# A change to a kernel

A Trainium2 kernel in Tile. Each change is traced through the code before it is run; then its result is given, and at the end why.

## The inputs

From the reference program:

~~~python
D_MODEL = 1024
BATCH = 1
SEQ = 512
DEPTH = 2
CTX_LEN = 256
GRID_W = 64
RWKV_HEADS = 8
RWKV_HEAD_DIM = 64
RWKV_W = RWKV_HEADS * RWKV_HEAD_DIM
DECAY_LORA = 64
ICLR_LORA = 64
GATE_LORA = 128
RWKV_COLS = 3 * RWKV_W + DECAY_LORA + ICLR_LORA + GATE_LORA
N_DIR = 2
DIFF_HEADS = 8
DIFF_HEAD_DIM = 32
DIFF_V_DIM = 2 * DIFF_HEAD_DIM
DIFF_QK = DIFF_HEADS * 2 * DIFF_HEAD_DIM
DIFF_W = DIFF_HEADS * DIFF_V_DIM
DIFF_COLS = 2 * DIFF_QK + DIFF_W
IN_COLS = RWKV_COLS + DIFF_COLS
MIX_W = RWKV_W + DIFF_W
D_FF = 4 * D_MODEL
Q_BLOCK = 128
ROPE_BASE = 10000.0
NORM_EPS = 1e-6
LNX_EPS = 64e-5
SUBLN_EPS = 1e-5
kernel_name = "hybrid_rwkv7_diffattn_dit"
_drawn_inputs = setup_inputs
def setup_inputs(seed: int = 0) -> dict:
    key = jax.random.key(seed)
    ks = jax.random.split(key, 32)
    f32 = jnp.float32
    D = D_MODEL
    nrm = lambda k, shape, s: jax.random.normal(k, shape, f32) * s
    return {
        "x": nrm(ks[0], (BATCH, SEQ, D), 1.0),
        "c": nrm(ks[1], (BATCH, D), 1.0),
        "ctx": nrm(ks[2], (BATCH, CTX_LEN, D), 1.0),
        "c_ctx": nrm(ks[3], (D,), 1.0),
        "ada_w": nrm(ks[4], (DEPTH, D, 6 * D), 0.5 * D ** -0.5),
        "ada_b": nrm(ks[5], (DEPTH, 6 * D), 0.02),
        "g_pre_mix": 1.0 + nrm(ks[6], (DEPTH, D), 0.02),
        "g_post_mix": 1.0 + nrm(ks[7], (DEPTH, D), 0.02),
        "g_pre_mlp": 1.0 + nrm(ks[8], (DEPTH, D), 0.02),
        "g_post_mlp": 1.0 + nrm(ks[9], (DEPTH, D), 0.02),
        "w_in": nrm(ks[10], (DEPTH, D, IN_COLS), D ** -0.5),
        "shift_mu": jax.random.uniform(ks[11], (DEPTH, RWKV_COLS), f32),
        "k_k": 0.85 + nrm(ks[12], (DEPTH, RWKV_W), 0.02),
        "k_a": 1.0 + nrm(ks[13], (DEPTH, RWKV_W), 0.02),
        "w0": jax.random.uniform(ks[14], (DEPTH, N_DIR, RWKV_W), f32, -3.0, 0.0),
        "w_b": nrm(ks[15], (DEPTH, N_DIR, DECAY_LORA, RWKV_W), 0.1),
        "a0": nrm(ks[16], (DEPTH, N_DIR, RWKV_W), 0.1),
        "a_b": nrm(ks[17], (DEPTH, N_DIR, ICLR_LORA, RWKV_W), 0.1),
        "g_b": nrm(ks[18], (DEPTH, GATE_LORA, RWKV_W), GATE_LORA ** -0.5),
        "r_k": nrm(ks[19], (DEPTH, RWKV_HEADS, RWKV_HEAD_DIM), 0.1),
        "lnx_g": 1.0 + nrm(ks[20], (DEPTH, RWKV_W), 0.02),
        "lnx_b": nrm(ks[21], (DEPTH, RWKV_W), 0.02),
        "lam_q1": nrm(ks[22], (DEPTH, DIFF_HEAD_DIM), 0.1),
        "lam_k1": nrm(ks[23], (DEPTH, DIFF_HEAD_DIM), 0.1),
        "lam_q2": nrm(ks[24], (DEPTH, DIFF_HEAD_DIM), 0.1),
        "lam_k2": nrm(ks[25], (DEPTH, DIFF_HEAD_DIM), 0.1),
        "subln_g": 1.0 + nrm(ks[26], (DEPTH, DIFF_V_DIM), 0.02),
        "w_out": nrm(ks[27], (DEPTH, MIX_W, D), MIX_W ** -0.5),
        "w_ff1": nrm(ks[28], (DEPTH, D, D_FF), D ** -0.5),
        "w_ff2": nrm(ks[29], (DEPTH, D_FF, D), D_FF ** -0.5),
    }
def setup_inputs(seed=0):
    import zlib
    import numpy as np
    out = dict(_drawn_inputs(seed))
    spreads = {}
    factors = {'g_pre_mix': 5.218,
     'g_post_mix': 6.535,
     'g_pre_mlp': 6.364,
     'g_post_mlp': 6.776,
     'k_k': 64.0,
     'k_a': 37.324,
     'a0': 5.614,
     'lnx_g': 64.0,
     'lnx_b': 64.0,
     'lam_q1': 8.0,
     'lam_k1': 8.0,
     'lam_q2': 46.644,
     'lam_k2': 23.642,
     'subln_g': 61.444}
    for name, (base, spread) in spreads.items():
        noise = np.random.default_rng([zlib.crc32(name.encode()), seed]).standard_normal(out[name].shape)
        drawn = base * np.exp(spread * noise) if base else spread * noise
        out[name] = jnp.asarray(drawn.astype(out[name].dtype))
    for name, factor in factors.items():
        out[name] = (out[name] * factor).astype(out[name].dtype)
    return out
~~~

## The kernel

This version passes the check below. Parts that the changes do not touch are left out, as marked.

~~~python
import math
from contextlib import ExitStack
from itertools import islice
import numpy as np
import concourse.bass as bass
import concourse.tile as tile
from concourse import mybir
F32 = mybir.dt.float32
F32R = mybir.dt.float32r
AF = mybir.ActivationFunctionType
ALU = mybir.AluOpType
AX = mybir.AxisListType
PSUM = bass.MemoryType.PSUM
# ... lines 14 to 16 left out
T = 768
# ... lines 18 to 44 left out
def shape_consts():
# ... lines 46 to 59 left out
    half, w = cc // 16, cc % 16
# ... lines 61 to 135 left out
class K:
    def __init__(self, tc, I, out, dbg=None, stop=None):
        self.tc, self.nc, self.I, self.out = tc, tc.nc, I, out
# ... lines 139 to 141 left out
    def n(self, s):
        self.uid += 1
        return f"{s}_{self.uid}"
    def pool(self, es, name, bufs, space=None, side=None):
        kw = {} if space is None else {"space": space}
        if side is not None:
            kw["side"] = side
        return es.enter_context(self.tc.tile_pool(name=self.n(name), bufs=bufs, reuse_waits="tile", **kw))
    def run(self):
        with ExitStack() as es:
# ... lines 152 to 155 left out
            self.dr = es.enter_context(self.tc.tile_pool(name="dr", bufs=1, space=DRAM))
# ... lines 157 to 161 left out
    def setup(self):
        nc, I = self.nc, self.I
# ... lines 164 to 168 left out
        self.ident, self.bones, self.hsel, self.mf, self.mb = (C(k) for k, _ in CCOLS)
# ... lines 170 to 176 left out
        self.sc = self.cp.tile([128, 8, 32], F32, name="sc")
        nc.gpsimd.memset(self.sc, 0.0)
        nc.vector.tensor_tensor(self.sc[:, :, 0:2], cc, th, ALU.mult)
        self.pc, self.dc, self.nlam, self.mods = [], [], [], {}
# ... lines 181 to 217 left out
    def ada_half(self, l, ch, hf, ps, tag):
        nc = self.nc
        acc = ps.tile([128, 128], F32, name=self.n("adar"), tag=tag, bufs=1 if tag == "a" else 2)
        for kp in range(4):
            raw = self.raw(self.I["ada_w"][l, ch, hf, kp // 2][:, 2 * (kp % 2):2 * (kp % 2) + 2], [128, 2, 512])
            for k in range(2):
                for g in range(4):
                    nc.tensor.matmul(acc[32 * g:32 * g + 32, :], self.sc[:, 2 * kp + k, :],
                                     raw[:, k, g * 128:g * 128 + 128], start=(kp + k == 0), stop=(kp == 3 and k == 1),
                                     skip_group_check=True)
# ... lines 228 to 230 left out
    def ada_cols(self, l, kind, ps, tag="m"):
# ... lines 232 to 237 left out
        for hf in range(2):
            sl = slice(4 * hf, 4 * hf + 4)
            for s in range(2):
                yield from self.ada_half(l, 3 * j + s, hf, ps, tag)
                row = self.rp.tile([128, 128], F32, name=self.n("row"), tag="row")
                nc.scalar.copy(row, self.acc)
                yield
                pt = ps.tile([128, 128], F32, name=self.n("adat"), tag=tag, bufs=1 if tag == "a" else 2)
# ... lines 246 to 261 left out
        for hf in range(2):
# ... lines 263 to 265 left out
            row = self.rp.tile([128, 128], F32, name=self.n("row"), tag="row")
# ... lines 267 to 305 left out
        for _ in gen:
# ... lines 307 to 321 left out
    def norm_T(self, xn, group, mods, hT, pool, ps, toks):
# ... lines 323 to 327 left out
        for kt in range(8):
            pt = ps()
            for j in range(2):
                nc.tensor.transpose(pt[:, j], xn[j][:, kt * 128:kt * 128 + 128], self.ident)
            a, b = Am[:, kt, group:group + 1], Bm[:, kt, group:group + 1]
            h = cut(hh[kt])
            f = pool.tile([128, 2, 128], F32, name=self.n("hf"), tag="hf", bufs=3)
            if kt % 2:
                nc.scalar.activation(f, pt, AF.Identity, scale=a, bias=b)
                nc.gpsimd.tensor_copy(h, f)
            else:
                nc.scalar.activation(h, pt, AF.Identity, scale=a, bias=b)
                nc.vector.tensor_scalar(f, pt, a, b, ALU.mult, ALU.add)
            o = (nc.gpsimd if kt % 2 else nc.vector).tensor_tensor(cut(hl[kt]), f, h.bitcast(F32), ALU.subtract)
        self.normed = o.ins
    def layer(self, l):
        nc, I = self.nc, self.I
        last = l == L - 1
        if l == 0:
# ... lines 347 to 351 left out
            with ExitStack() as es:
# ... lines 353 to 355 left out
                ps = self.pool(es, "n0p", 2, PSUM)
                hh, hl = self.hT
                xT = np_.tile([128, 8, T], F32, name="xT", bufs=1)
                gen = self.ada_cols(0, "mix", ps)
                next(gen)
                for i in range(6):
                    x = xp.tile([128, 1024], F32, name=self.n("x"), tag="x")
                    nc.scalar.dma_start(x, self.xsrc[i])
                    junk = np_.tile([128, 1024], F32, name=self.n("junk"), tag="junk", bufs=3)
# ... lines 365 to 368 left out
                    for hf in range(2):
                        pt = ps.tile([128, 4, 128], F32, name=self.n("pt"), tag="pt")
                        for k in range(4):
                            kt = hf * 4 + k
                            nc.tensor.transpose(pt[:, k, :], junk[:, kt * 128:kt * 128 + 128], self.ident)
                        dst = xT[:, hf * 4:hf * 4 + 4, i * 128:i * 128 + 128]
                        if hf == 0:
                            nc.scalar.copy(dst, pt)
                        else:
                            nc.vector.tensor_copy(dst, pt)
                Am, Bm = self.mods[(0, "mix")]
                for q in gen:
                    if q is None:
                        continue
                    for kt in range(4 * q, 4 * q + 4):
                        f = np_.tile([128, T], F32, name=self.n("hf"), tag="hf", bufs=2)
                        for g, sl in ((1, slice(0, 256)), (0, slice(256, 768))):
# ... lines 386 to 409 left out
    def phase_wr(self, l, last):
        nc, tc, I = self.nc, self.tc, self.I
# ... lines 412 to 418 left out
        qd = [[dr.tile([128, T], F32, name=f"qd{l}_{j}_{s}") for s in range(2)] for j in range(8)]
        LAT, CTX, ALL = slice(256, 768), slice(0, 256), slice(0, 768)
        i0 = 2 if last else 0
        esl, esr, esp = ExitStack(), ExitStack(), ExitStack()
        wpw = [self.pool(esl, "wp", 1) for _ in range(2)]
        zp = self.pool(esl, "zp", 2)
        z1p = self.pool(esl, "z1p", 1)
        pm = self.pool(esl, "pm", 2, PSUM)
# ... lines 427 to 430 left out
        p1 = self.pool(esr, "p1", 2, PSUM, side="right")
        psc = self.pool(esr, "psc", 2, PSUM, side="right")
# ... lines 433 to 446 left out
        def unit(shape, products, evac):
# ... lines 448 to 455 left out
            pend.append(lambda: evac(ps))
        def big(pairs, n):
            step = 6 if n == 512 else 12
            def products(ps):
                yield from ((1.3 for _ in self.mm3(ps, pairs, step)))
# ... lines 461 to 475 left out
        def qk_post(j, raw, wc):
            def rot(ps):
                nc.tensor.matmul(ps, perm, raw[:, LAT], start=True, stop=True)
            def evac(ps):
# ... lines 480 to 492 left out
                pend.append(split)
            return lambda: unit([128, 512], small(rot, 0.9), evac)
        def qk_evac(j, sl, wc, box):
            def evac(ps):
                if not box:
                    box.append(zp.tile([128, T], F32, name=self.n("qraw"), tag="qraw"))
                nc.scalar.activation(box[0][:, sl], ps, AF.Copy, scale=32.0 ** -0.5 if j < 4 else 1.0)
                if sl is LAT:
                    posts.append((clock[0], qk_post(j, box[0], wc)))
            return evac
        def sums_post(q, sq, sl):
            def mm(ps):
                nc.tensor.matmul(ps, self.hsel[:, q * 8:q * 8 + 8], sq[:, sl], start=True, stop=True)
            def evac(ps):
                if q == 0 and sl is CTX:
                    sums.append(z1p.tile([8, T], F32, name=self.n("ssum"), tag="ssum"))
# ... lines 509 to 512 left out
                if q == 3 and sl is LAT:
                    posts.append((clock[0] + 1, rnorm_post))
            return lambda: unit([8, sl.stop - sl.start], small(mm, 0.9 if sl is LAT else 0.45), evac)
        sums = []
        def rnorm_post():
            def mm(ps):
                for i in range(6):
                    nc.tensor.transpose(ps[:, i, :], sums[0][:, i * 128:i * 128 + 128], self.ident[0:8, 0:8])
            def evac(ps):
                rn = self.sm.tile([128, 48], F32, name=self.n("rn"), tag="rn", bufs=1)
# ... lines 523 to 525 left out
                for q in range(4):
                    box = []
                    for g in range(2):
                        posts.append((clock[0] + 1 + q // 2, kk_post(q, g, r6, box)))
            yield from unit([128, 6, 8], small(mm, 0.3), evac)
        def kk_post(q, g, r6, box):
            n3 = 4 if g == 0 else 2
            sl = slice(g * 512, g * 512 + n3 * 128)
            def mm(ps):
# ... lines 535 to 540 left out
                for i in range(n3):
                    ti = g * 4 + i
                    nc.tensor.transpose(ps[:, i * 128:i * 128 + 128], box[0][:, ti * 128:ti * 128 + 128], self.ident)
# ... lines 544 to 549 left out
        def vt_post(q, g, zr, box):
            n3 = 4 if g == 0 else 2
            def mm(ps):
                if g == 0:
                    box.append(zp.tile([128, T], F32, name=self.n("vs"), tag="qraw"))
                for i in range(n3):
                    ti = g * 4 + i
                    nc.tensor.transpose(ps[:, i * 128:i * 128 + 128], zr[:, ti * 128:ti * 128 + 128], self.ident)
            def evac(ps):
                vs = box[0]
                nc.scalar.copy(vs[:, g * 512:g * 512 + n3 * 128], ps)
# ... lines 561 to 565 left out
        def gate_post(q, sl, zr, box, rg):
            def mm(ps):
                if sl is LAT:
                    box.append(zp.tile([128, T], F32, name=self.n("gs"), tag="qraw"))
                nc.tensor.matmul(ps, gb[:, q * 128:q * 128 + 128], zr[:, sl], start=True, stop=True)
            def evac(ps):
                nc.scalar.copy(box[0][:, sl], ps)
# ... lines 573 to 575 left out
        def rw_evac(j, sl, wc, box):
# ... lines 577 to 579 left out
            def evac(ps):
# ... lines 581 to 585 left out
                nc.scalar.copy(z[:, a:b], ps)
                nc.scalar.activation(zr[:, sl], ps, AF.Identity, scale=mu1)
                nc.gpsimd.tensor_tensor(s[:, sl], z[:, a - 1:b - 1], z[:, a + 1:b + 1], ALU.add)
                if sl is LAT:
                    pend.append(finish)
            def finish():
# ... lines 592 to 599 left out
                if 4 <= j < 8:
                    sq = zp.tile([128, T], F32, name=self.n("sq"), tag="zs")
                    nc.scalar.activation(sq, zr, AF.Square, scale=self.P(l, "kk")[:, j - 4:j - 3])
                    for x in (CTX, LAT):
                        posts.append((now, sums_post(j - 4, sq, x)))
                if 8 <= j < 12:
                    b2 = []
                    for g in range(2):
                        posts.append((now, vt_post(j - 8, g, zr, b2)))
                if j == 13:
                    nc.scalar.activation(zr[:, rg], zr[:, rg], AF.Tanh, scale=0.5)
                    nc.vector.tensor_scalar(zr[:, rg], zr[:, rg], 0.5, 0.5, ALU.mult, ALU.add)
                    for q in range(4):
                        b2 = []
                        for x in ((LAT,) if last else (LAT, CTX)):
                            posts.append((now, gate_post(q, x, zr, b2, rg)))
            return evac
        def stream(order):
            loads = (r for p in order for r in self.halves(I["w_in"][l, p], [128, 8, 256]))
            ring = [next(loads) for _ in range(3)]
            def feed():
                for _ in range(2):
# ... lines 622 to 624 left out
            for n, p in enumerate(order):
                wh, wl = w
                nxt = lambda: self.split_w(None, [128, 8, 256], feed(), wpw[(n + 1) % 2])
                if p >= 11:
# ... lines 629 to 636 left out
                    for i, b in turns:
                        tk = slice(i * 128, i * 128 + 128)
                        cs = slice((p - 11 + b) * 256, (p - 11 + b) * 256 + 256)
# ... lines 640 to 644 left out
                        yield from unit([128, 256], big([(hh[k][:, tk], hl[k][:, tk], wb[0][:, k, :], wb[1][:, k, :])
                                                         for k in range(8)], 256),
                                        lambda ps, i=i, cs=cs: nc.scalar.copy(vn[:, i, cs], ps))
# ... lines 648 to 650 left out
                else:
                    for c in range(2):
                        cs = slice(c * 128, c * 128 + 128)
# ... lines 654 to 675 left out
        def stacks(h):
            j, o = h // 2, (h % 2) * 64
            qs = st.tile([128, 2, T], F32R, name=self.n("qs"), tag="qs")
            ks = st.tile([128, 2, T], F32R, name=self.n("ks"), tag="ks")
            rg = LAT if last else ALL
            for b in range(4):
                nc.gpsimd.dma_start(qs[32 * b:32 * b + 32, :, rg],
                                    qd[j][b // 2][o:o + 64, rg].rearrange("(h p) t -> p h t", p=32))
                nc.gpsimd.dma_start(ks[32 * b:32 * b + 32, :, :],
                                    qd[4 + j][b % 2][o:o + 64, :].rearrange("(h p) t -> p h t", p=32))
            return qs, ks
        def stA(h, i, qs, ks):
            nk = 2 if i < 2 else 6
            tk = slice(i * 128, i * 128 + 128)
            e = []
            ls = self.sm.tile([128, 2], F32, name=self.n("ll"), tag="ll")
            for br in range(2):
                sc = psc.tile([128, nk * 128], F32, name=self.n("sc"), tag="sc")
                for k0 in range(0, nk * 128, 512):
                    k1 = min(k0 + 512, nk * 128)
                    nc.tensor.matmul(sc[:, k0:k1], qs[:, br, tk], ks[:, br, k0:k1], start=True, stop=True)
                nm = self.sm.tile([128, 1], F32, name=self.n("nm"), tag="nm")
                nc.vector.tensor_reduce(nm, sc, AX.X, ALU.max, negate=True)
                ee = ep.tile([128, nk * 128], F32, name=self.n("e"), tag=f"e{br}")
                nc.scalar.activation(ee, sc, AF.Exp, bias=nm, accum_out=ls[:, br:br + 1])
                e.append(ee)
            return h, i, nk, e, ls
        def stB(s):
# ... lines 704 to 710 left out
            for k0 in range(0, nk, 4):
                k1 = min(k0 + 4, nk)
                pt = p1.tile([128, (k1 - k0) * 128], F32, name=self.n("ptr"), tag="tr")
                for k in range(k0, k1):
                    nc.tensor.transpose(pt[:, (k - k0) * 128:(k - k0) * 128 + 128],
                                        e[0][:, k * 128:k * 128 + 128], self.ident)
                if k0 == 0:
                    nc.scalar.copy(pT[:, k0 * 128:k1 * 128], pt)
                else:
                    nc.vector.tensor_copy(pT[:, k0 * 128:k1 * 128], pt)
            return h, i, nk, pT, ri
        ots = {}
        def stC(s):
            h, i, nk, pT, ri = s
            if h // 2 not in ots:
                ots[h // 2] = ap.tile([128, 6, 128], F32, name=self.n("ot"), tag="ot", bufs=2)
# ... lines 727 to 732 left out
        def subln(j):
# ... lines 734 to 738 left out
            nc.vector.tensor_reduce(s8, sq.rearrange("p i (h c) -> p (i h) c", h=2), AX.X, ALU.add)
# ... lines 740 to 746 left out
            for k0 in range(0, nt, 4):
                k1 = min(k0 + 4, nt)
                pt = p1.tile([128, (k1 - k0) * 128], F32, name=self.n("otp"), tag="tr")
                for k in range(k0, k1):
                    nc.tensor.transpose(pt[:, (k - k0) * 128:(k - k0) * 128 + 128], o[:, k, :], self.ident)
                nc.scalar.activation(oT[:, k0 * 128:k1 * 128], pt, AF.Identity, scale=self.Q(l, "subs"))
# ... lines 753 to 761 left out
        per = FILLS[l]
        sk = {0: stacks(0)}
        sa, sb, sn = [], [], Fill()
        for n in range(len(items) + 2):
# ... lines 766 to 772 left out
            if n < len(items):
# ... lines 774 to 779 left out
                sa.append(stA(h, i, *sk[h]))
# ... lines 781 to 788 left out
            if sa and n > 0 and (n < len(items) and len(sa) > 1 or n >= len(items)):
                sb.append(stB(sa.pop(0)))
# ... lines 791 to 818 left out
    def recurrence(self, l, last, es, side):
        nc, tc, I, dr = self.nc, self.tc, self.I, self.dr
# ... lines 821 to 823 left out
        setp = [self.pool(es, "sets", 1) for _ in range(4)]
        one = self.pool(es, "one", 1)
        pms = [self.pool(es, "pmr", 1, PSUM) for _ in range(2)]
        def bank(shape):
            p = pms.pop(0)
            pms.append(p)
            return p.tile(shape, F32, name=self.n("pb"), tag="m")
        late = {}
        wab = pwp.tile([128, 2, 512], F32, name=self.n("wab"))
        nc.sync.dma_start(wab, I["wab"][l].rearrange("d p c -> p d c"))
        ltz = [tp.tile([128, 2, 128], F32, name=self.n("ltz")) for _ in range(2)]
        for z in ltz:
            nc.gpsimd.memset(z, 0.0)
# ... lines 837 to 845 stand in the diff
        def tau(n, d):
            return n if d == 0 else (1, 0, 5, 4, 3, 2)[n]
        def prep_a(n, d, pp):
            need_y = not (last and n < 2)
            tok = slice(tau(n, d) * 128, tau(n, d) * 128 + 128)
            lt = ltz[d]
            if pp == 0:
                for a in range(2):
                    ps = slice(64 * a, 64 * a + 64)
                    nc.sync.dma_start(lt[ps, a, :], self.zd[16, ps, tok])
            ld = tp.tile([128, 6, 128], F32, name=self.n("ld"), tag="ld", bufs=3)
            j0 = 0 if need_y else 2
            nc.sync.dma_start(ld[:, j0:6, :], self.zd[3 * pp + j0:3 * pp + 6, :, tok].rearrange("j p t -> p j t"))
            pw = bank([128, 2, 2, 128])
            for p in range(2):
                cs = slice((pp + p) * 128, (pp + p) * 128 + 128)
                nc.tensor.matmul(pw[:, p, :, :], wab[:, d, cs], lt, start=True, stop=True, skip_group_check=True)
            th = tp.tile([128, 2, 128], F32, name=self.n("th"), tag="th", bufs=2)
            ta = tp.tile([128, 2, 128], F32, name=self.n("ta"), tag="ta", bufs=2)
# ... lines 865 to 872 left out
        def prep_b(n, d, pp, ld, th, ta):
            need_y = not (last and n < 2)
            if pp == 0:
                i = (2 * n + d) % 6
                if i not in kept:
                    kept[i] = setp[i].tile([128, 4096], F32, name=self.n("S"), tag="S")
                S = kept[i]
                dcv = one.tile([128, 8], F32, name=self.n("dc"), tag=f"dc{d}", bufs=3)
                sets[(n, d)] = (S[:, 0:1024].rearrange("p (u t) -> p u t", u=8),
                                S[:, 1024:2048].rearrange("p (u t) -> p u t", u=8),
                                S[:, 2048:4096].rearrange("p (u h t) -> p u h t", u=8, h=2), dcv)
            KR, BN, G, dcv = sets[(n, d)]
            msk = self.mf if d == 0 else self.mb
            nn = 128 if need_y else 64
# ... lines 887 to 890 left out
            us = slice(2 * pp, 2 * pp + 4)
            r, k, kk = (ld[:, 2 * a:2 * a + 2, :] for a in range(3))
            sg = tp.tile([128, 4, 65], F32, name=self.n("sg"), tag="sg", bufs=2)
            nc.gpsimd.memset(sg[:, :, 0:1] if d == 0 else sg[:, :, 64:65], 0.0)
            nc.gpsimd.tensor_scalar(sg[:, :, off:off + 64], v4(th), 0.5, 0.5, ALU.mult, ALU.add)
            cs = tp.tile([128, 4, 65], F32, name=self.n("cs"), tag="cs", bufs=2)
# ... lines 897 to 901 left out
            ex = tp.tile([128, 4, 65], F32, name=self.n("ex"), tag="ex", bufs=2)
            nc.scalar.activation(ex, cs, AF.Exp, scale=-EM)
            xi = tp.tile([128, 4, 65], F32, name=self.n("xi"), tag="sg", bufs=2)[:, :, 0:64]
# ... lines 905 to 912 left out
            BK = tp.tile([128, 4, 128], F32, name=self.n("BK"), tag="BK", bufs=2)
            nc.vector.tensor_tensor(rv(BK[:, :, 0:64]), b3(v4(ta)), b3(xi), ALU.mult)
            nc.vector.tensor_tensor(BK[:, :, 64:128], v4(m1), xi, ALU.mult)
            nc.gpsimd.tensor_tensor(rv(KR[:, us, 0:64]), b3(v4(kk)), b3(ex[:, :, 1 - off:65 - off]), ALU.mult)
            if need_y:
                nc.gpsimd.tensor_tensor(KR[:, us, 64:128], v4(r), ex[:, :, off:off + 64], ALU.mult)
            nc.gpsimd.tensor_copy(dcv[:, us], ex[:, :, 64 if d == 0 else 0])
            yield
            for hf in range(2):
                hs = slice(hf * 64, hf * 64 + 64)
                pgt = bank([128, 4, 128])
                for u in range(4):
                    nc.tensor.matmul(pgt[:, u, 0:nn], BK[hs, u, :], KR[hs, 2 * pp + u, 0:nn],
                                     start=True, stop=True, skip_group_check=True)
                nc.vector.tensor_tensor(G[:, us, hf, 0:nn], pgt[:, :, 0:nn],
                                        msk[:, 0:nn].unsqueeze(1).to_broadcast([128, 4, nn]), ALU.mult)
            yield
            pt = bank([128, 512])
            for u in range(4):
                nc.tensor.transpose(pt[:, u * 128:u * 128 + 128], BK[:, u, :], self.ident)
            nc.scalar.copy(BN[:, us, :].rearrange("p u t -> p (u t)"), pt)
# ... lines 934 to 936 left out
        def preps():
            todo = [(n, d, pp) for n in range(6) for d in range(2) for pp in (0, 2)]
            nxt = prep_a(*todo[0])
            for i, it in enumerate(todo):
# ... lines 941 to 945 left out
                if it[1:] == (1, 2):
                    ready.append(it[0])
# ... lines 948 to 953 left out
        def relay(n, d):
            if n not in das:
                das[n] = dr.tile([64, 1024], F32, name=self.n("da"))
            G = sets[(n, d)][2]
            for bl in range(2):
                bs = slice(32 * bl, 32 * bl + 32)
                nc.sync.dma_start(das[n][base(d, bl), :].rearrange("u (s t) -> s u t", s=32),
                                  G[bs, :, :, bs].rearrange("s u h t -> s (u h) t"))
        def base(d, bl):
            b = (bl + d) % 2 * 32 + d * 16
            return slice(b, b + 16)
# ... lines 965 to 977 left out
        def inv(n):
            N = iv.tile([128, 32, 32], F32, name=self.n("N"), tag="N", bufs=2)
            W = iv.tile([128, 16, 32], F32, name=self.n("W"), tag="W", bufs=2)
            da = das[n].rearrange("u (i r t) -> u i r t", r=2, t=32)
            for par in range(2):
                ps = slice(64 * par, 64 * par + 64)
# ... lines 984 to 993 left out
            nc.scalar.copy(R, W.rearrange("p s t -> p t s"))
# ... lines 995 to 1002 left out
            for d in range(2):
                for bl in range(2):
                    bs = slice(32 * bl, 32 * bl + 32)
# ... lines 1006 to 1011 left out
        def merge(n):
            TT = tts.pop(n)
            Gs = [sets[(n, d)][2].rearrange("s u h t -> s (u h) t") for d in range(2)]
            a, e = slice(0, 32), slice(32, 64)
# ... lines 1016 to 1018 left out
            for u in range(16):
                nc.tensor.matmul(zps[e, u, :], Gs[0][a, u, 32:64], TT[a, u, :],
                                 start=True, stop=True, skip_group_check=True)
                nc.tensor.matmul(zps[a, u, :], Gs[1][e, u, 0:32], TT[e, u, :],
                                 start=True, stop=True, skip_group_check=True)
            nc.scalar.copy(Z.rearrange("p u (i r) -> p u r i", r=2), zps.rearrange("p u (r i) -> p u r i", r=2))
            nps = get([64, 16, 32])
            for u in range(16):
                nc.tensor.matmul(nps[a, u, :], Z[e, u, :], Gs[0][e, u, 32:64],
                                 start=True, stop=True, skip_group_check=True)
                nc.tensor.matmul(nps[e, u, :], Z[a, u, :], Gs[1][a, u, 0:32],
                                 start=True, stop=True, skip_group_check=True)
            nc.vector.tensor_copy(Gs[0][a, :, 32:64], nps[a])
            nc.scalar.copy(Gs[1][e, :, 0:32], nps[e])
# ... lines 1033 to 1039 stand in the diff
                t0 = tau(n, d) * 128 + q * 64
                uv = uvp.tile([128, 8, 64], F32, name=self.n("uv"), tag=f"uv{d}", bufs=2)
# ... lines 1042 to 1068 stand in the diff
            if not final:
# ... lines 1070 to 1108 stand in the diff
        def finish(ti):
            Yt = ytiles[ti][0]
            tok = slice(ti * 128, ti * 128 + 128)
            if "Y" in self.dbg and l == self.dbg.get("layer", 0):
                nc.sync.dma_start(self.dbg["Y"][tok, :], Yt)
            if ti < 2:
                rk = fp.tile([128, 2, 4, 128], F32, name=self.n("frk"), tag="frk")
                v = fp.tile([128, 4, 128], F32, name=self.n("fv"), tag="fv")
                sq = fp.tile([128, 512], F32, name=self.n("ysq"), tag="ysq")
            else:
                if not spare:
                    S = kept[3].rearrange("p (a c) -> p a c", a=2)
                    spare.extend([S[:, 0], S[:, 1]])
# ... lines 1122 to 1129 left out
            y3 = Yt.rearrange("p (h c) -> p h c", h=8)
            s8 = self.sm.tile([128, 8], F32, name=self.n("y8"), tag="y8")
            nc.vector.tensor_reduce(s8, y3, AX.X, ALU.add)
# ... lines 1133 to 1135 left out
            nc.scalar.activation(sq, Yt, AF.Square)
            v8 = self.sm.tile([128, 8], F32, name=self.n("v8"), tag="v8")
            nc.vector.tensor_reduce(v8, sq.rearrange("p (h c) -> p h c", h=8), AX.X, ALU.add)
            rs = self.rstd(v8, 64.0, 64e-5, 8)
            nc.vector.tensor_tensor(y3, y3, rs.unsqueeze(2).to_broadcast([128, 8, 64]), ALU.mult)
            yield
            nc.gpsimd.tensor_tensor(r, r, k, ALU.mult)
            nc.gpsimd.tensor_tensor(r, r, self.P(l, "rk").rearrange("p (q c) -> p q c", q=2).unsqueeze(3).to_broadcast([128, 2, 2, 128]), ALU.mult)
            pb = bank([128, 4, 128])
            nc.tensor.matmul(pb.rearrange("p j t -> p (j t)"), self.bones, r, start=True, stop=True)
            nc.vector.tensor_tensor(v, pb, v, ALU.mult)
            gt = rk[:, 0]
            nc.sync.dma_start(gt, self.gd[:, :, tok].rearrange("j p t -> p j t"))
# ... lines 1149 to 1155 stand in the diff
                                     bias=self.P(l, "lnb")[:, p:p + 1])
            nc.gpsimd.tensor_tensor(o1, o1, v, ALU.add)
            nc.vector.tensor_tensor(o1, o1, gt, ALU.mult)
            nc.sync.dma_start(self.od[0:4, :, tok].rearrange("j p t -> p j t"), o1)
            yield
        def prologue():
            while 1 not in ready:
                yield next(prepg)
# ... lines 1164 to 1180 stand in the diff
            for kd, how in kinds:
                ada.add((self.ada_rows if how == "rows" else self.ada_cols)(l, kd, pa, "a"))
            if l == 0:
                ada.add(self.ada_cols(1, "mix", pa, "a"))
            work = Fill()
            prep_until(1)
            for n in range(6):
                if n == 0:
                    merge(0)
                    merge(1)
                elif n < 5:
                    self.now(inv(n + 1))
                for j in range(2):
                    nst = 0
                    for _ in step(n, j):
# ... lines 1196 to 1200 left out
                        for _ in range(4):
                            if n < 4 and n + 2 not in ready:
                                next(prepg)
                if n < 4:
                    prep_until(n + 2)
                while done:
                    work.add(finish(done.pop(0)))
            work.drain()
            ada.drain()
            if l == self.dbg.get("layer", 0) and "orT" in self.dbg:
# ... lines 1211 to 1217 stand in the diff
        nc = self.nc
        junk = junk()
        ss = self.sm.tile([128, 1], F32, name=self.n("ss"), tag="ss")
        nc.scalar.activation(junk, ob, AF.Square, accum_out=ss)
        r = self.rstd(ss, 1024.0, 1e-6, 1)
        nc.vector.scalar_tensor_tensor(ob, ob, r, Gb, ALU.mult, ALU.mult)
        nc.vector.tensor_tensor(x, x, ob, ALU.add)
    def load_gb(self, l, kind, pool):
        Gb = pool.tile([128, 2, 1024], F32, name=self.n("Gb"))
        gd = self.mods[(l, kind, "row")]
# ... lines 1228 to 1230 left out
    def phase_o(self, l, last):
        nc, tc, I, dr = self.nc, self.tc, self.I, self.dr
        pairs = ([] if last else [(0, 1)]) + [(3, 4), (2, 5)]
        tiles = [i for p in pairs for i in p]
        self.fes = ExitStack()
        self.wus = [self.pool(self.fes, "wu", 1, side="right") for _ in range(2)]
        self.hT = hh, hl = self.new_hT()
        with ExitStack() as es:
            olp = self.pool(es, "ol", 3)
            W = [self.w_tiles([128, 8, 256], self.pool(es, "wp", 1)) for _ in range(4)]
            op = self.pool(es, "op", 1)
            t2 = self.pool(es, "ot2", 1)
            ppt = self.pool(es, "ppt", 2, PSUM)
            pm = [self.pool(es, "pmo", 1, PSUM) for _ in range(4)]
            units = 0
            pt = lambda: ppt.tile([128, 2, 128], F32, name=self.n("pt"), tag="pt")
            junk = lambda: t2.tile([128, 1024], F32, name=self.n("junk"), tag="junk")
            def part(kg, i):
                o = olp.tile([128, 4, 128], F32, name=self.n("ol"), tag="ol")
                tk = slice(i * 128, i * 128 + 128)
# ... lines 1251 to 1265 left out
            self.xm = [dr.tile([128, 1024], F32, name=f"xm{l}_{i}") for i in range(6)]
            order = [4, 5, 6, 7, 0, 1, 2, 3]
            for pair in pairs:
                xs = []
                for i in pair:
                    tk = slice(i * 128, i * 128 + 128)
                    ob = op.tile([128, 1024], F32, name=self.n("ob"), tag="ob", bufs=4)
                    for pc in range(4):
# ... lines 1274 to 1278 left out
                        nc.scalar.copy(ob[:, pc * 256:pc * 256 + 256], pv)
                    x = t2.tile([128, 1024], F32, name=self.n("x"), tag="x", bufs=4)
# ... lines 1281 to 1285 left out
                    xs.append(ob)
                self.norm_T(xs, 1 if pair[0] < 2 else 0, self.mods[(l, "mlp")], self.hT, t2, pt,
# ... lines 1288 to 1291 left out
    def phase_f(self, l, last):
        nc, tc, I, dr = self.nc, self.tc, self.I, self.dr
# ... lines 1294 to 1300 left out
        H = [slice((i0 + nt * a) * 128, (i0 + nt * a) * 128 + W) for a in range(2)]
        HS = [slice(0, W), slice(W, 2 * W)]
        add, sub = ALU.add, ALU.subtract
        with ExitStack() as es:
            sp = self.pool(es, "fs", 1)
            sq = [sp.tile([128, 2 * W], F32, name=self.n("fs")) for _ in range(4)]
            ssp = self.pool(es, "fss", 2)
            fap = [self.pool(es, "fa", 1) for _ in range(4 if last else 2)]
            wus = self.wus + [self.pool(es, "wu", 1) for _ in range(4 if last else 1)]
# ... lines 1310 to 1312 left out
            acc = [None] * i0 + [op.tile([128, 1024], F32, name=self.n("acc")) for _ in range(i0, 6)]
            U2 = [op.tile([128, 512], F32, name=self.n("fu")) for _ in range(nt)]
            pm2 = self.pool(es, "pmg", 4, PSUM)
            pm = self.pool(es, "pmf", 4, PSUM)
# ... lines 1317 to 1326 left out
            def unit(src, m, pool=None):
                if pool is None:
                    pool = wus.pop(0)
                    wus.append(pool)
# ... lines 1331 to 1366 left out
            def weights():
                while len(ready) < ahead:
                    ready.append(next(coming, None))
# ... lines 1370 to 1376 left out
            def ff1_plain(extra):
                ws = []
                def piece(pc):
                    while len(ws) <= pc:
                        ws.append([])
                        for k in range(2):
                            n = 2 * len(ws) - 2 + k
                            ws[-1].append(unit(load(n % 3, lines(k, len(ws) - 1, 0)), 4, extra if n == 3 else None))
                    return ws[pc]
                for i, j in groups:
                    for c in range(4):
                        w = piece(c // 2)
                        cs = slice(c % 2 * 128, c % 2 * 128 + 128)
# ... lines 1390 to 1396 left out
            def ff1(b):
                for c in range(4):
                    if c % 2 == 0:
                        w = [weights(), weights()]
                    cs = slice(c % 2 * 128, c % 2 * 128 + 128)
                    for t0, t1 in ((i0 * 128, i0 * 128 + 512),) + (() if last else ((512, T),)):
                        p = bank(t1 - t0)
                        self.now(self.mm3(p, [(w[k // 4][0][:, k % 4, cs], w[k // 4][1][:, k % 4, cs],
                                               hh[k][:, t0:t1], hl[k][:, t0:t1]) for k in range(8)]))
                        square(sq[c][:, t0 - i0 * 128:t1 - i0 * 128], p)
            xs = [dr.tile([128, 1024], F32, name=f"xs{l}_{i}") for i in range(6)]
            def split_s(x, pool=None):
                if pool is None:
                    pool = fap.pop(0)
                    fap.append(pool)
# ... lines 1412 to 1420 left out
            def ff2(b):
# ... lines 1422 to 1426 left out
                def times(a, w, old=None, pool=pm2):
                    res = []
                    for i in range(nt):
                        tk = slice(i * 128, i * 128 + 128)
                        p = old[i] if old else bank(512, pool)
                        self.now(self.mm3(p, [(a[0][:, k, tk], a[1][:, k, tk], w[0][:, k, :], w[1][:, k, :])
                                              for k in range(2)], start=old is None))
                        res.append(p)
                    return res
                def gather(dst, ps, fresh=False):
                    for d, p in zip(dst, ps):
                        if b == 0 and fresh:
                            nc.scalar.copy(d, p)
                        else:
                            nc.vector.tensor_tensor(d, p, d, add)
                t0, t1 = acc[i0:i0 + nt], acc[i0 + nt:]
                C11, Z, Q, V = ([t[:, o:o + 512] for t in ts] for ts in (t0, t1) for o in (0, 512))
# ... lines 1444 to 1446 left out
                X = times(a11, weights())
                gather(U2, X, True)
                times(a12, weights(), X)
                gather(C11, X, True)
# ... lines 1451 to 1454 left out
                Y = times(s3, weights())
                gather(V, Y, True)
                times(a22, weights(), Y)
                gather(Q, Y, True)
# ... lines 1459 to 1461 left out
                Y = times(s1, weights())
                gather(V, Y)
                times(split_s(S4), weights(), Y)
                gather(Z, Y, True)
# ... lines 1466 to 1469 left out
            def end(pe, pools):
# ... lines 1471 to 1474 left out
                wide = lambda tag, bufs: pe.tile([128, 1024], F32, name=self.n(tag), tag=tag, bufs=bufs)
                Gb = []
                for a in range(2):
                    Gb.append(wide("gb", 2))
# ... lines 1479 to 1487 left out
                for i in range(i0, 6):
                    a, tk = (i - i0) // nt, slice((i - i0) % nt * 128, (i - i0) % nt * 128 + 128)
# ... lines 1490 to 1500 left out
                    else:
                        nc.sync.dma_start(xs[i], x)
# ... lines 1503 to 1520 left out
            self.xsrc = xs
# ... lines 1522 to 1527 left out
    I = {k: nc.dram_tensor("in_" + k, v.shape, mybir.dt.from_np(v.dtype), kind="ExternalInput").ap()
         for k, v in A.items()}
# ... lines 1530 to 1534 left out
~~~

## The check

Each version is built for the chip and then run in the instruction-level simulator with its race detector on. The run must end, and the outputs must be finite and agree with the reference within bounds. A version can fail by a data race, a semaphore race, a deadlock, NaN or inf, wrong values, a read of memory that it has not written, or a refusal by the build. The simulator fills memory that was never written with NaN and refuses most reads of bytes that still belong to an earlier tile. Tile gives a tile its slot at its first write; tiles of one tag take their slots in the order in which the code first writes them, while other ready work may be reordered; a deadlock over slots is found when the kernel is built.

## Change 1, to the kernel above

~~~diff
--- before.py
+++ after.py
@@ -837,9 +837,8 @@
         scm = tp.tile([128, 260], F32, name=self.n("scm"))
         nc.gpsimd.memset(scm, 1.0)
         nc.gpsimd.memset(scm[:, 0:260:65], 0.0)
-        sbd = one.tile([128, 2, 4, 128], F32, name=self.n("sbd"))
-        nc.gpsimd.memset(sbd, 0.0)
-        sc = [one.tile([128, 4, 64], F32, name=self.n("sc")) for _ in range(2)]
+        state = lambda d: one.tile([128, 4, 64], F32, name=self.n("sc"), tag=f"sc{d}", bufs=2)
+        sc = [state(d) for d in range(2)]
         for s in sc:
             nc.gpsimd.memset(s, 0.0)
         ytiles, sets, kept, das = {}, {}, {}, {}
@@ -1033,7 +1032,6 @@
         def step(n, j):
             need_y = not (last and n < 2)
             final = n == 5 and j == 1
-            mw = 128 if need_y else 64
             S = []
             for d in range(2):
                 q = j if d == 0 else 1 - j
@@ -1042,27 +1040,31 @@
                 ld = nc.sync.dma_start(uv[64:128], self.vnd[t0:t0 + 64, :].rearrange("t (h c) -> t h c", h=8))
                 self.gate = ld
                 KR, BN, G, dcv = sets[(n, d)]
-                S.append(dict(q=q, t0=t0, uv=uv, KR=KR, BN=BN, G=G, dc=dcv))
+                S.append(dict(q=q, t0=t0, uv=uv, KR=KR, BN=BN, G=G, dc=dcv, old=sc[d]))
+            half = lambda h: slice((h % 2) * 64, (h % 2) * 64 + 64)
+            odd_first = [h + 1 - 2 * (h % 2) for h in range(8)]
+            def from_state(out, s, c0):
+                for h in odd_first:
+                    hs = half(h)
+                    nc.tensor.matmul(out[hs, h // 2, :], s["KR"][hs, h - h % 2 + s["q"], c0:c0 + 64], s["old"][hs, h // 2, :],
+                                     start=False, stop=False, skip_group_check=True)
             for d in range(2):
                 s = S[d]
-                q = s["q"]
-                X = s["X"] = px[d].tile([128, 512], F32, name=self.n("X"), tag=f"X{d}")
-                for h in range(8):
-                    w = mw if h == 0 else 64
-                    nc.tensor.matmul(X[0:w, h * 64:h * 64 + 64], s["G"][64:128, h - h % 2 + q, h % 2, 0:w],
-                                     s["uv"][64:128, h, :], start=(h == 0), stop=False, skip_group_check=True)
-                for p in range(4):
-                    nc.tensor.matmul(X[0:mw, p * 128:p * 128 + 128], s["KR"][:, 2 * p + q, 0:mw], sbd[:, d, p, :],
-                                     start=False, stop=False, skip_group_check=True)
+                X = s["X"] = px[d].tile([128, 2, 4, 64], F32, name=self.n("X"), tag=f"X{d}")
+                for h in odd_first:
+                    nc.tensor.matmul(X[half(h), 0, h // 2, :], s["G"][64:128, h - h % 2 + s["q"], h % 2, 0:64],
+                                     s["uv"][64:128, h, :], start=(h < 2), stop=False, skip_group_check=True)
+                from_state(X[:, 0], s, 0)
                 xs = s["xs"] = xsd[d]
-                nc.scalar.mul(xs[0:64], X[0:64, :], -1.0)
+                for hf in range(2):
+                    nc.scalar.mul(xs[0:64, hf], X[hf * 64:hf * 64 + 64, 0], -1.0)
                 yield
             for d in range(2):
                 s = S[d]
-                up = us[:, d]
+                up = s["X"][:, 1]
                 for h in range(8):
-                    nc.tensor.matmul(up[(h % 2) * 64:(h % 2) * 64 + 64, h // 2, :], s["G"][:, h - h % 2 + s["q"], h % 2, 0:64],
-                                     s["xs"][:, h * 64:h * 64 + 64], start=True, stop=True, skip_group_check=True)
+                    nc.tensor.matmul(up[half(h), h // 2, :], s["G"][:, h - h % 2 + s["q"], h % 2, 0:64],
+                                     s["xs"][:, h % 2, h // 2, :], start=True, stop=True, skip_group_check=True)
                 for hf in range(2):
                     nc.scalar.copy(s["uv"][0:64, hf:8:2, :], up[hf * 64:hf * 64 + 64])
                 yield
@@ -1070,39 +1072,35 @@
                 for d in range(2):
                     s = S[d]
                     q = s["q"]
-                    sp = us[:, d]
+                    sp = s["X"][:, 1]
                     for h in range(8):
-                        hs = slice((h % 2) * 64, (h % 2) * 64 + 64)
-                        nc.tensor.matmul(sp[hs, h // 2, :], s["BN"][:, h - h % 2 + q, hs], s["uv"][:, h, :],
+                        nc.tensor.matmul(sp[half(h), h // 2, :], s["BN"][:, h - h % 2 + q, half(h)], s["uv"][:, h, :],
                                          start=True, stop=True, skip_group_check=True)
                     tt = uvp.tile([128, 4, 64], F32, name=self.n("st"), tag="st")
-                    nc.vector.tensor_tensor(tt, sp, sc[d], ALU.add)
+                    nc.vector.tensor_tensor(tt, sp, s["old"], ALU.add)
                     dcv = s["dc"][:, q:8:2].unsqueeze(2).to_broadcast([128, 4, 64])
+                    sc[d] = state(d)
                     nc.vector.tensor_tensor(sc[d], tt, dcv, ALU.mult)
-                    for hf in range(2):
-                        hs = slice(hf * 64, hf * 64 + 64)
-                        nc.scalar.copy(sbd[hs, d, :, hs], sc[d][hs])
                     yield
             if need_y:
                 for d in range(2):
                     s = S[d]
-                    X = s["X"]
+                    Y = yp.tile([128, 4, 64], F32, name=self.n("Yb"), tag="Yb")
                     for h in range(8):
-                        ks = slice(0, 64 if h == 0 else 128)
-                        nc.tensor.matmul(X[64:128, h * 64:h * 64 + 64],
-                                         s["G"][ks, h - h % 2 + s["q"], h % 2, 64:128],
-                                         s["uv"][ks, h, :], start=False, stop=(h == 7), skip_group_check=True)
+                        nc.tensor.matmul(Y[half(h), h // 2, :], s["G"][:, h - h % 2 + s["q"], h % 2, 64:128],
+                                         s["uv"][:, h, :], start=(h < 2), stop=False, skip_group_check=True)
+                    from_state(Y, s, 64)
                     ti, hp = s["t0"] // 128, (s["t0"] // 64) % 2
                     if ti not in ytiles:
                         ytiles[ti] = [fp.tile([128, 512], F32, name=self.n("Y"), tag="Y", bufs=4), {}]
                     Yt, seen = ytiles[ti]
-                    yo = Yt[hp * 64:hp * 64 + 64, :]
+                    yo = Yt[:, hp * 256:hp * 256 + 256].rearrange("p (j c) -> p j c", j=4)
                     if hp not in seen:
                         seen[hp] = 1
-                        nc.scalar.copy(yo, X[64:128, :])
+                        nc.scalar.copy(yo, Y)
                     else:
                         seen[hp] = 2
-                        nc.vector.tensor_tensor(yo, X[64:128, :], yo, ALU.add)
+                        nc.vector.tensor_tensor(yo, Y, yo, ALU.add)
                     if len(seen) == 2 and min(seen.values()) == 2:
                         done.append(ti)
                     yield
@@ -1149,7 +1147,12 @@
             yield
             pt = bank([128, 4, 128])
             for p in range(4):
-                nc.tensor.transpose(pt[:, p, :], Yt[:, p * 128:p * 128 + 128], self.ident)
+                for hp in range(2):
+                    for hf in range(2):
+                        hs = slice(hf * 64, hf * 64 + 64)
+                        c0 = hp * 256 + p * 64
+                        nc.tensor.matmul(pt[hs, p, hp * 64:hp * 64 + 64], Yt[hs, c0:c0 + 64], self.ident[hs, hs],
+                                         start=True, stop=True, skip_group_check=True)
             o1 = sq.rearrange("p (j t) -> p j t", j=4)
             for p in range(4):
                 nc.scalar.activation(o1[:, p, :], pt[:, p, :], AF.Identity, scale=self.P(l, "lng")[:, p:p + 1],
@@ -1164,17 +1167,17 @@
             yield from inv(0)
             yield from inv(1)
         def rest():
-            nonlocal uvp, fp, px, us, xsd
+            nonlocal uvp, fp, px, yp, xsd
             side.drain()
             setp.extend([self.pool(es, "sets", 1) for _ in range(2)])
             uvp = self.pool(es, "uvp", 2)
-            xsd = [uvp.tile([128, 512], F32, name=self.n("xs"), bufs=1) for _ in range(2)]
+            xsd = [uvp.tile([128, 2, 4, 64], F32, name=self.n("xs"), bufs=1) for _ in range(2)]
             for x in xsd:
                 nc.gpsimd.memset(x[64:128], 0.0)
             fp = self.pool(es, "fp", 1)
             pg, pa, *px = (self.pool(es, "pg", 1, PSUM) for _ in range(4))
             late["pg"] = lambda shape: pg.tile(shape, F32, name=self.n("pg"), tag="g")
-            us = self.pool(es, "pus", 1, PSUM).tile([128, 2, 4, 64], F32, name=self.n("us"))
+            yp = self.pool(es, "pyb", 1, PSUM)
             pms.append(self.pool(es, "pmr", 1, PSUM))
             ada = Fill()
             kinds = (("mix", "rows"), ("mlp", "cols"), ("mlp", "rows"))
@@ -1211,7 +1214,7 @@
                 for j in range(4):
                     nc.sync.dma_start(self.dbg["orT"][j], self.od[j])
         done, spare = [], []
-        uvp = fp = px = us = xsd = None
+        uvp = fp = px = yp = xsd = None
         side.add(prologue())
         return rest
     def post_norm(self, ob, Gb, x, junk):
~~~

### Trace

1. The hunks, in order.
- Hunk 1: removes `sbd` and its memset; `sc[d]` becomes a two-slot tile with tag `sc{d}`.
- Hunk 2: removes `mw`.
- Hunk 3: stores `old=sc[d]`. `X` becomes `[128, 2, 4, 64]` in `px[d]`, and the heads go to partition halves in `odd_first` order. `from_state` adds K=64 matmuls, the negation is split in two, and `up` moves to `X[:, 1]`.
- Hunk 4: `sp` moves to `X[:, 1]`; a new state tile is made per step; `Y` is a new PSUM tile with tag `Yb`; `yo` becomes a column slice of `Yt`.
- Hunk 5: 4 transposes into `pt` become 16 matmuls of size 64×64.
- Hunk 6: `xsd` is reshaped; PSUM pool `pus` is replaced by `pyb`.
- Hunk 7: renames `us` to `yp`.

2. Space. `X` takes 2·4·64·4 = 2048 bytes, one bank as before. `Y` takes 1024 bytes, padded to one bank, and `us` held one bank, so the PSUM count is unchanged. In SBUF `sbd` frees 4096 bytes and the extra state slots add 2·1024.

3. State slots. Tile A of tag `sc0` is memset at setup. At (n=0, j=0) `old` is A and the new tile B takes the second slot. At (0,1) `old` is B, and new tile C needs A's slot. A's last reader is `from_state(Y, s, 64)` of step (0,0), traced before C's write, so no cycle forms. Middle steps alternate the same way. At (5,1) `final` makes no tile, and `old` is the one from (5,0). `Y` reads `s["old"]`, the state before the update, as the old `KR`·`sbd` product did. `Yb` has one slot; each `Y` is read by its copy or add before the next is written.

4. Written-bits of `X[:, 0]`. `odd_first` = [1,0,3,2,5,4,7,6].
- h=1 has `start` and writes partitions 64:128, columns 0:64; h=0 has `start` and writes partitions 0:64.
- The Trainium skill's page "PSUM — Partial Sum Buffer" says a first matmul clears the bits of the whole bank over the quadrants it writes, and keeps the data. So h=1 clears quadrants 2–3 and h=0 clears quadrants 0–1.
- h=3..6 find clear bits in columns 64:256 and overwrite. `from_state` finds them set and adds.

`up` and `sp` use `start=True` in columns 256:512. That clears bits only, after `X[:, 0]` has finished accumulating. `Y` follows the same pattern with h=0, 1 first.

5. Layout. Head h lands at `X[half(h), 0, h//2]`. The line `xs[0:64, hf] = -X[hf*64:…, 0]` moves it to `xs[:, h%2, h//2]`, which the `up` matmul reads. Rows 64:128 of `xs` are covered by `memset(x[64:128], 0.0)`. The old block-diagonal `sbd` selected `KR[hs]`·`sc[hs]`, which `from_state` now computes directly. The old `ks` cut for h=0 existed because the 128-wide first matmul already held rows 64:128; with a separate `Y`, full K is right for every head. In `Yt`, partition is (hf, token) and column is (hp, p, c). The reduction `(h c), h=8` still groups 64 channels of one head for one token. The matmul `Yt[hs, c0:c0+64].T @ ident[hs, hs]` gives channel by token at `pt[hs, p, hp*64:]`, the old layout. Lines 1133–1135 and 1122–1129 are left out. The printed arithmetic agrees.

6. Row tiles in `X`. Every G matmul reads `G[64:128]` and `uv[64:128]`, so it is K=64 on row tile 64. In `from_state`, odd h reads partitions 64:128 (row tile 64) and even h reads 0:64 (row tile 0). The d=0 sequence into one bank:
- G: h=1 (row 64, out 64:128), h=0 (row 64, out 0:64), …, h=7 (row 64, out 64:128), h=6 (row 64, out 0:64).
- `from_state`: h=1 (row 64, out 64:128), h=0 (row 0, out 0:64), h=3 (row 64, out 64:128), h=2 (row 0, out 0:64), and so on.

Quadrants 2–3 see row tile 64 only. Quadrants 0–1 are written by row tile 64 (G, even h) and then by row tile 0 (`from_state`, even h). Both are 64×64 tiles. From-state h=0 also accumulates onto the very bytes that G h=0 wrote.

7. Is anything between G h=6 and from-state h=0 an ordering? Only from-state h=1 stands between them, on row tile 64 and the other column tile, which `odd_first` puts there. The Trainium skill's page "TensorE: Matmul & The Clock Gate" says tiled matmuls start and end in program order but overlap, with starts about 4 ns apart. So one intervening matmul on another tile does not make G h=6 finish before from-state h=0 begins. Tile gives two TensorE instructions queue order only and puts no semaphore between writes from different row tiles of one tile. The PSUM page states that writes from different row tiles of one tiling mode into one bank and quadrant collide, and that software must separate them. The old code followed the K=64 G matmuls with K=128 matmuls over the full array, so it never had two 64-row tiles in this bank. The pair is new, and it is met at n=0, j=0, d=0.

8. Other row-tile places.
- Within `from_state`, row tile 0 always writes quadrants 0–1 and row tile 64 writes quadrants 2–3. They share a bank but not a quadrant, so they do not collide under the bank-by-quadrant rule; a rule by whole bank would flag them as well.
- `pt` in `finish` has the same diagonal pattern, hf=0 to hs 0:64 and hf=1 to 64:128.
- `Y` has K=128 matmuls followed by diagonal K=64 ones, a different tiling mode.
- `up` comes after the ScalarE `xs` writes through its operand, so a semaphore separates it from `from_state`.

9. Cross-engine use of `X`'s bank. The `scalar.mul` reads, the `up` writes, the `scalar.copy` reads, the `sp` writes and the vector add are all on one tile, and Tile serializes same-bank pairs of two engines within a tensor. The next step's `X` waits for the release in the one-buffer pool. Operands: `tensor_tensor(tt, sp, old)` and `tensor_tensor(yo, Y, yo)` each have one PSUM input and start at partition 0. Matmul lhsT and rhs start partitions match in every new call. The removed `scalar.copy` into `sbd` ordered only reads of `sbd`, and the new reads of `old` get their own waits.

10. Weighing. Slots, space, written-bits and layout close. `stop` is never set on the `Y` group, but the last flag has no effect on the bits. The open fault is step 7: row tiles 64 and 0 write quadrants 0–1 of `X`'s bank with queue order only, on every step from the first. It comes before any output exists. The uncertainty is whether the detector counts the intervening from-state h=1 matmul as separation. The forecast is a PSUM bank conflict reported as a data race.

Verdict before the run: it fails with a data race (chance of passing: 40 in 100).

### Result

The version failed with a data race.

~~~text
PsumBankConflict: PSUM bank conflict (core 0): PE WRITE(X_1214_5297) and the earlier PE WRITE(X_1214_5297) both use PSUM bank 4, partitions 0-31, and nothing orders them: the earlier instruction is PE instruction #2420 and engine PE is only synchronized with PE instructions through #2378. PSUM collision: two Tensor Engine matmuls from different row tiles (stationary operands at SBUF partitions 64 and 0, tiling mode 64x64) write the same PSUM bank quadrant (partitions 0-63 and 0-63) without ordering. The PE array runs different row tiles of one tiling mode concurrently; on trn2 this is NRT error 1004 (PSUM_COLLISION) at 4 or more fp32 columns per matmul and silently wrong sums at 1-2 columns.
Prior Instruction I-5305 :  PE Matmult out=[dt.float32@X_1214_5297_set+192:[[512, 64], [1, 64]]] in=[dt.float32@uv_1212_5293_set+33152:[[512, 64], [1, 64]], dt.float32@S_732_3656_set+265728:[[4096, 64], [1, 64]]] start_tensor_calc=False stop_tensor_calc=False tile_size=(64, 64) tile_position=(64, 0) 
Current Instruction I-5307 :  PE Matmult out=[dt.float32@X_1214_5297_set:[[512, 64], [1, 64]]] in=[dt.float32@sc_714_3609_set:[[256, 64], [1, 64]], dt.float32@S_732_3656_set:[[4096, 64], [1, 64]]] start_tensor_calc=False stop_tensor_calc=False tile_size=(64, 64) tile_position=(0, 0) 
~~~

## Trying a fix

Step 7 found it. I-5305 is the G matmul of h=6, tile_position (64, 0), output offset 192; I-5307 is `from_state` for h=0, position (0, 0). Both write X_1214_5297 in bank 4 as 64x64 tiles. The G product needs full K, against zeroed `uv[0:64]`.

~~~diff
--- before.py
+++ after.py
@@ -1039,4 +1039,5 @@
                 uv = uvp.tile([128, 8, 64], F32, name=self.n("uv"), tag=f"uv{d}", bufs=2)
                 ld = nc.sync.dma_start(uv[64:128], self.vnd[t0:t0 + 64, :].rearrange("t (h c) -> t h c", h=8))
+                nc.gpsimd.memset(uv[0:64], 0.0)
                 self.gate = ld
                 KR, BN, G, dcv = sets[(n, d)]
@@ -1053,6 +1054,6 @@
                 X = s["X"] = px[d].tile([128, 2, 4, 64], F32, name=self.n("X"), tag=f"X{d}")
                 for h in odd_first:
-                    nc.tensor.matmul(X[half(h), 0, h // 2, :], s["G"][64:128, h - h % 2 + s["q"], h % 2, 0:64],
-                                     s["uv"][64:128, h, :], start=(h < 2), stop=False, skip_group_check=True)
+                    nc.tensor.matmul(X[half(h), 0, h // 2, :], s["G"][:, h - h % 2 + s["q"], h % 2, 0:64],
+                                     s["uv"][:, h, :], start=(h < 2), stop=False, skip_group_check=True)
                 from_state(X[:, 0], s, 0)
                 xs = s["xs"] = xsd[d]
~~~

G writes now span all 128 rows, so the only 64-row tiles in each quadrant come from one row tile. The zero rows add nothing if G is finite, and `up` already reads the same G rows. Tile orders the memset before the matmul and the later `u` copy after it. No space is added. The main risk is whether a full-row write followed by a 64-row write is accepted; `Y` rests on the same pattern. Chance of passing: 82 in 100.

The patched version passed the check.

The run confirms that the detector accepts full-K G matmuls followed by the diagonal `from_state` ones; the patched version was not run on a chip. The patch cures the pair: no 64-row tile of G remains in `X`. "The G product needs full K" is too strong, since a real wait would also serve. It costs a memset per `uv` tile, for which the G matmuls wait. No printed place shows the same slip.

## Why change 1 failed

The deciding rule is in the message and on the PSUM page of step 7: row tiles of one tiling mode run concurrently, and their writes to one bank and quadrant need ordering that queue order does not give. A chip would be harmed: at 64 columns per matmul, both sources give error 1004. Before the change, the K=64 G matmuls were followed by K=128 `KR` matmuls, with no second 64-row tile beside them.

The trace in hindsight. Step 7 decided it and named the reported pair.

Step 7's "never had two 64-row tiles in this bank" is false. The old Y loop wrote `X[64:128, ...]` for h=0 with `ks = slice(0, 64)`, which is row tile 0. The `xs` and `uv` waits on ScalarE separated that write from the row-64 G matmuls.

The result settles step 10's doubt: the intervening h=1 matmul is no separation. The patched version keeps step 8's diagonal patterns in `from_state`, `pt` and `Y`, and the simulator accepts them. Step 5 rested partly on left-out lines of `finish`. Step 3's last reader of tile A holds only where `need_y` is true. In the last layer at n < 2 no `Y` is built, and the last reader is `tensor_tensor(tt, sp, s["old"], ALU.add)`, which also precedes C's write.

To carry over. When a change replaces full-K matmuls with K=64 ones, list each matmul's input start partition and output quadrants per PSUM bank. Two different row tiles of one tiling mode that write the same quadrant of one bank need a real wait or an explicit drain between them, and another matmul of that mode in the queue is neither.
